# A change to a kernel

A Trainium2 kernel in raw Bass. Each change is traced through the code before it is run; then its result is given, and at the end why.

## The inputs

From the reference program:

~~~python
D_MODEL = 1024
BATCH = 1
SEQ = 256
DEPTH = 1
HEAD_DIM = 64
N_HEADS_TOTAL = D_MODEL // HEAD_DIM
N_HEADS_MOBA = N_HEADS_TOTAL // 2
N_HEADS_SWA = N_HEADS_TOTAL - N_HEADS_MOBA
N_KV_SWA = 2
GQA_GROUP = N_HEADS_SWA // N_KV_SWA
MIX_WIDTH = N_HEADS_TOTAL * HEAD_DIM
MOBA_BLOCK = 256
MOBA_TOPK = 3
MOBA_QCHUNK = 16
SWA_WINDOW = 128
N_BUCKETS = 32
MAX_DISTANCE = 128
D_FF = 4 * D_MODEL
EPS = 1e-6
W_A = N_HEADS_MOBA * HEAD_DIM
W_QB = N_HEADS_SWA * HEAD_DIM
W_KVB = N_KV_SWA * HEAD_DIM
D_IN = 3 * W_A + W_QB + 2 * W_KVB
MLSTM_HEADS = 4
MLSTM_DH = 128
MLSTM_W = MLSTM_HEADS * MLSTM_DH
MLSTM_CHUNK = 128
CONV_W = 5
N_MGATES = 4 * MLSTM_HEADS
DIFF_HEADS = 4
DIFF_DH = 64
DIFF_DV = 2 * DIFF_DH
DIFF_QK_W = DIFF_HEADS * 2 * DIFF_DH
DIFF_W = DIFF_HEADS * DIFF_DV
Q_BLOCK = 128
OFF_MQ = 0
OFF_MK = OFF_MQ + MLSTM_W
OFF_MV = OFF_MK + MLSTM_W
OFF_MO = OFF_MV + MLSTM_W
OFF_MG = OFF_MO + MLSTM_W
OFF_DQ = OFF_MG + N_MGATES
OFF_DK = OFF_DQ + DIFF_QK_W
N_BRANCH = 2
def setup_inputs(seed=0):
    out = dict(first_inputs(seed))
    for name, value in second_inputs(seed + 1).items():
        if name != "x":
            out[name + "_2"] = value
    return out
def setup_inputs(seed=0):
    import zlib
    import numpy as np
    out = dict(_drawn_inputs(seed))
    spreads = {}
    factors = {'sinks': 6.57,
     'b1': 4.704,
     'b2': 8.0,
     'norm_mix_g_2': 6.773,
     'conv_b_2': 8.0,
     'mlstm_norm_g_2': 8.0,
     'diff_lam_2': 5.033,
     'diff_norm_g_2': 8.0,
     'norm_ffn_g_2': 8.0,
     'norm_f_g_2': 5.704}
    for name, (base, spread) in spreads.items():
        noise = np.random.default_rng([zlib.crc32(name.encode()), seed]).standard_normal(out[name].shape)
        drawn = base * np.exp(spread * noise) if base else spread * noise
        out[name] = __import__('jax').numpy.asarray(drawn.astype(out[name].dtype))
    for name, factor in factors.items():
        out[name] = (out[name] * factor).astype(out[name].dtype)
    return out
~~~

## The kernel

This version passes the check below. Parts that the changes do not touch are left out, as marked.

~~~python
from contextlib import ExitStack
import math
import numpy as np
import concourse.bass as bass
from concourse import mybir
ALU = mybir.AluOpType
ACT = mybir.ActivationFunctionType
AX_X = mybir.AxisListType.X
F32 = mybir.dt.float32
BF16 = mybir.dt.bfloat16
F32R = mybir.dt.float32r
P = 128
S = 256
D = 1024
NT = S // P
KD = D // P
# ... lines 17 to 24 left out
CAP = 32
D_EXP = 2048
EPS = 1e-6
BIG = 3e38
MASKED = -1e30
LAM_INIT = 0.8 - 0.6 * math.exp(-0.3 * 0)
GATE0 = 2048
DIFF0 = GATE0 + 16
SLOT = 2048
RING = 12
N_ADA0, N_WIN, N_ADA12, N_WOUT, N_W1, N_W2, N_MIX2, N_GATES2, N_UP, N_WOUT2 = 8, 9, 16, 4, 16, 16, 14, 8, 4, 4
PRELUDE = N_ADA0 + N_WIN + N_ADA12 + N_WOUT + N_W1 + N_W2 + N_MIX2 + N_GATES2 + N_UP + N_WOUT2
UNIT = 4 * SLOT
# ... lines 38 to 43 stand in the diff
G_ADA0 = 0
G_WIN = G_ADA0 + N_ADA0
G_ADA12 = G_WIN + N_WIN
G_WOUT = G_ADA12 + N_ADA12
G_MLP = G_WOUT + N_WOUT
G_MIX2 = G_MLP + N_W1 + N_W2
G_GATES2 = G_MIX2 + N_MIX2
G_UP = G_GATES2 + N_GATES2
G_WOUT2 = G_UP + N_UP
G_EXPERTS = G_WOUT2 + N_WOUT2
assert G_EXPERTS == PRELUDE
RAW = (G_MLP, G_MIX2)
SPLIT = [g for g in range(PRELUDE) if g >= G_WIN and not G_ADA12 <= g < G_WOUT and g not in RAW]
BY_POOL = [g for g in SPLIT if G_MIX2 <= g < G_UP]
BY_DVE = [g for g in SPLIT if g not in BY_POOL]
# ... lines 59 to 65 left out
C_KEEPB = C_KEEPF + S
C_DIST = C_KEEPB + S
C_ONEHOT = C_DIST + NT * S
C_MASK = C_ONEHOT + 384
C_END = C_MASK + 384
A_GAIN, A_BADA, A_B1, A_ROWS = 0, 32, 80, 112
B_CONVW, B_CONVB, B_NMIX, B_NFFN, B_MLN, B_DNG, B_ROWS = 0, 40, 48, 56, 64, 68, 69
def shape_constants():
    c = np.zeros((P, C_END), np.float32)
# ... lines 75 to 82 left out
    for t in range(NT):
        c[:, C_DIST + t * S:C_DIST + (t + 1) * S] = np.abs(t * P + p[:, None] - np.arange(S)[None, :])
    dist = S - 1 - np.arange(383)
    n = np.maximum(dist, 0)
    half = BUCKETS // 2
    large = half + (np.log(np.maximum(n, 1).astype(np.float32) / half) / math.log(128 / half) * half).astype(np.int32)
    bucket = np.where(n < half, n, np.minimum(large, BUCKETS - 1))
    c[bucket, C_ONEHOT + np.arange(383)] = 1.0
    c[:8, C_MASK:C_MASK + 383] = np.where(dist < 0, MASKED, 0.0)
    c[8:16, C_MASK:C_MASK + 383] = np.where((dist < 0) | (dist >= 128), MASKED, 0.0)
    return c
def build_program(nc, A, out, bias_scratch):
    with ExitStack() as ctx:
        def sb(name, shape, dt=F32):
# ... lines 97 to 102 stand in the diff
        arena = sb("arena", [P, ARENA])
        arena_at = nc.sbuf_base - 4 * ARENA
        wR = nc.alloc_sbuf_tensor_at("wR", [P, 2, 2, SLOT], F32R, offset=ring_at + 4 * RING_P * SLOT)
        hR = nc.alloc_sbuf_tensor_at("hR", [P, 2, KD, S], F32R, offset=ring_at + 4 * (RING_P + 4) * SLOT)
        fR = nc.alloc_sbuf_tensor_at("fR", [P, 2, 2 * MLP_HALF, S], F32R, offset=arena_at)
        expert_ring = nc.alloc_sbuf_tensor_at("expert_ring", [P, BUFFERS, UNIT], F32, offset=ring_at)
        const = sb("const", [P, C_END])
        const_at = nc.sbuf_base - 4 * C_END
        ident = const[:, C_IDENT:C_IDENT + P]
        slotrow = const[:, C_SLOTROW:C_SLOTROW + CAP]
        keepf = const[:, C_KEEPF:C_KEEPF + S]
        keepb = const[:, C_KEEPB:C_KEEPB + S]
        dist = const[:, C_DIST:C_DIST + NT * S]
        onehot = const[0:BUCKETS, C_ONEHOT:C_ONEHOT + 384]
        maskrow = const[0:HEADS, C_MASK:C_MASK + 384]
        xres = sb("xres", [P, NT, D])
        xres_at = nc.sbuf_base - 4 * NT * D
        hT = sb("hT", [P, KD, S])
        hT_at = nc.sbuf_base - 4 * KD * S
        ybuf = sb("ybuf", [P, NT, D])
        work = sb("work", [P, NT, D])
        cols = sb("cols", [P, A_ROWS + B_ROWS])
        colA = cols[:, 0:A_ROWS]
        colB = cols[:, A_ROWS:A_ROWS + B_ROWS]
        ones = sb("ones", [P, P])
        stats = sb("stats", [P, 7, 6])
        eps = sb("eps", [P, 1])
        foreseen = sb("foreseen", [P, 1])
        half_sq = sb("half_sq", [P, NT, 4])
# ... lines 132 to 138 stand in the diff
        fold = sb("fold", [P, 2, KD])
        sinkbc = sb("sinkbc", [P, 8])
        relb = sb("relb", [BUCKETS, HEADS])
        router = sb("router", [P, KD, EXPERTS])
        gain_rows = sb("gain_rows", [P, KD])
        lam = sb("lam", [P, 8])
        mgate = sb("mgate", [P, KD, 16])
        bmg = sb("bmg", [100, 1])
        def view(at, *shape):
            n = int(np.prod(shape))
            assert at + n <= ARENA, (at, shape)
            v = arena[:, at:at + n]
            if len(shape) == 2:
# ... lines 152 to 162 left out
        G1 = view(12032, D)
        G2 = view(13056, D)
        b2bc = view(14080, D)
        att_s = view(15104, HEADS, 8)
        modrow = view(15232, 3, 512)
        probs = work[:, 0, 0:768].rearrange("p (b n) -> p b n", b=2)
        probsT = work[:, 1, 0:768].rearrange("p (b n) -> p b n", b=2)
# ... lines 170 to 183 left out
        bn6 = view(16800, 16, 6)
        wg = view(9760, KD, 100)
        mixin = ybuf
        xeT = nc.alloc_sbuf_tensor_at("xeT", [P, 2, KD, GROUP * CAP], F32, offset=hT_at)
        sel = [nc.alloc_sbuf_tensor_at("sel0", [P, EXPERTS, CAP], F32, offset=arena_at + 4 * 16384),
               nc.alloc_sbuf_tensor_at("sel1", [P, EXPERTS, CAP], F32, offset=crep_at)]
        weighted = nc.alloc_sbuf_tensor_at("weighted", [P, 2, NT, 4, CAP], F32, offset=const_at + 4 * C_KEEPF)
        top_rows = nc.alloc_sbuf_tensor_at("top_rows", [P, 3, S], F32, offset=const_at + 4 * C_ONEHOT)
        left = top_rows[0:EXPERTS, 0:2, :]
        taken = top_rows[0:EXPERTS, 2, :]
        router_s = mgate[:, :, :].rearrange("p k n -> p (k n)")
        aff = router_s[:, 0:32].rearrange("p (t e) -> p t e", t=NT)
        rankc = router_s[:, 32:64].rearrange("p (t e) -> p t e", t=NT)
# ... lines 197 to 202 stand in the diff
        PS = ctx.enter_context(nc.psum_tensor("PS", [P, 8, 512], F32))
        sums = PS[:, 4:8, :].rearrange("p (t b) n -> p t (b n)", t=NT)
        loaded = [ctx.enter_context(nc.semaphore(f"loaded{i}")) for i in range(RING_P)]
        unit_loaded = [ctx.enter_context(nc.semaphore(f"unit_loaded{i}")) for i in range(BUFFERS)]
        second_loaded = [ctx.enter_context(nc.semaphore(f"second_loaded{i}")) for i in range(BUFFERS)]
        slot_rounded, slot_split_dve, slot_split_pool = sems("slot_rounded slot_split_dve slot_split_pool")
        (slots_used, ident_in, consts_in, c_in, x_in, rows_in, rows_in_pool, late_in, mg_in, ones_set, cols_turned, cols_set, bias_rows, bias_row_set,
         bias_stored, bias_in, bias_copied, c_acted, crep_set, bg_in, gfinal_in) = sems(
            "slots_used ident_in consts_in c_in x_in rows_in rows_in_pool late_in mg_in ones_set cols_turned cols_set bias_rows bias_row_set "
            "bias_stored bias_in bias_copied c_acted crep_set bg_in gfinal_in")
        modrow_set, mod_turned, modcol_set, folded, g_spread, g_ready = sems(
            "modrow_set mod_turned modcol_set folded g_spread g_ready")
        dve_chain, act_chain, pool_chain = sems("dve_chain act_chain pool_chain")
        win_out = sems("win_out_dve win_out_act")
        kswap_in, = sems("kswap_in")
        scored, logit_set, negmax_set, exp_set, probs_set, probs_turned, probsT_set, weighed = sems(
            "scored logit_set negmax_set exp_set probs_set probs_turned probsT_set weighed")
        wout_first, y1_gained = sems("wout_first y1_gained")
        w1_relu, w1_out, w2_done, half_squared, half_biased, y2_gained, x1_set, x2_set = sems("w1_relu w1_out w2_done half_squared half_biased y2_gained x1_set x2_set")
        mix_out = sems("mix_out_dve mix_out_act")
        (gate_rows, gate_rows_set, gate_ln, gate_m, gate_em, gate_cols, gate_cols_set, pads_set, wg_set,
         bmg_set, conv_set, qk_set, lam_dots, lam_exps, lam_set) = sems(
            "gate_rows gate_rows_set gate_ln gate_m gate_em gate_cols gate_cols_set pads_set wg_set "
            "bmg_set conv_set qk_set lam_dots lam_exps lam_set")
        (unit_scored, unit_read, unit_arg, unit_exp, unit_comb, unit_turned, unit_T, unit_out, raw_set,
         gates_out) = sems(
            "unit_scored unit_read unit_arg unit_exp unit_comb unit_turned unit_T unit_out raw_set gates_out")
        osig_set, gsig_set, var2_set, root2_set, factors2_set, diff_normed, mixed = sems(
            "osig_set gsig_set var2_set root2_set factors2_set diff_normed mixed")
        (logit16, negmax16, exp16, aff_set, aff_rows, best_set, left_set, taken_set, rank_set, rank_cols, sel_set, sel_rest_set,
         weighted_set, seeded, gathered, xe_out) = sems(
            "logit16 negmax16 exp16 aff_set aff_rows best_set left_set taken_set rank_set rank_cols sel_set sel_rest_set "
# ... lines 235 to 241 stand in the diff
            if n in (POST1, N2, POST2, N3):
                return 2 * (n - (n in (N2, N3))) + 2 * t + (n in (N2, N3)) + 1
            return 2 * n + t + 1
        normed, turned = sems("normed turned")
        placed = sems("placed_dve placed_act")
        act_rounded, act_split = sems("act_rounded act_split")
        att_rounded, att_split, ff_split = sems("att_rounded att_split ff_split")
        T1, T2, T3, TBRANCH, T4 = range(5)
        TMIXED = 4
        def slot(g):
            return ring[:, (g + 3) % RING_P, :]
        def arrived(eng, g):
            eng.wait_ge(loaded[g % RING_P], 16 * (g // RING_P + 1))
        def used(g):
            return g + 1
        def pieces(g):
            at = SLOT // 4 if g in BY_POOL else SLOT // 2
            return slice(0, at), slice(at, SLOT)
        def halves(g, part):
            return wR[:, SPLIT.index(g) % 2, part, :]
        def split_done(eng, g):
            by, sem = (BY_POOL, slot_split_pool) if g in BY_POOL else (BY_DVE, slot_split_dve)
            eng.wait_ge(sem, 2 * (by.index(g) + 1))
        def round_slot(eng, g):
            n = SPLIT.index(g)
            arrived(eng, g)
            if n >= 2:
                eng.wait_ge(slots_used, used(SPLIT[n - 2]))
            for piece in pieces(g):
                nc.scalar.activation(halves(g, 0)[:, piece], slot(g)[:, piece], ACT.Copy).then_inc(slot_rounded, 1)
        def residue_slot(eng, by, g):
            n = SPLIT.index(g)
            sem = slot_split_pool if g in BY_POOL else slot_split_dve
            arrived(eng, g)
            for i, piece in enumerate(pieces(g)):
                eng.wait_ge(slot_rounded, 2 * n + i + 1)
                by.tensor_tensor(halves(g, 1)[:, piece], slot(g)[:, piece], halves(g, 0)[:, piece], ALU.subtract)\
# ... lines 279 to 290 stand in the diff
            def __call__(self, instruction):
                self.n += 1
                instruction.then_inc(self.sem, 1)
                self.eng.wait_ge(self.sem, self.n)
        def qk_chunks(chunk):
            v = qkT[:, chunk:chunk + 2, :].rearrange("p m (t s) -> p (m t) s", t=NT)
            return v if chunk in (4, 6) else v[:, :, ::-1]
        def by_rows(w):
            return w.rearrange("(k p) n -> p k n", p=P)
        w_in, w_out, w_ada = by_rows(A["w_in"][0]), by_rows(A["w_out"][0]), A["w_ada"][0]
        w1, w2 = by_rows(A["w1"][0]), by_rows(A["w2"][0])
        w_in2, w_out2 = by_rows(A["w_in_2"][0]), by_rows(A["w_out_2"][0])
        up_a, up_b = by_rows(A["w_up_a_2"][0]), by_rows(A["w_up_b_2"][0])
# ... lines 304 to 307 left out
        for k in range(8):
            loads.append((slot, ada_rows[k, :, 0:SLOT]))
        for i in range(N_WIN):
            loads.append((k8, w_in[:, :, 256 * i:256 * (i + 1)]))
        for r in (1, 2):
            for k in range(8):
                loads.append((slot, ada_rows[k, :, r * SLOT:(r + 1) * SLOT]))
        for i in range(N_WOUT):
            loads.append((k8, w_out[:, :, 256 * i:256 * (i + 1)]))
        for half in range(2):
            for i in range(half * MLP_HALF, (half + 1) * MLP_HALF):
                loads.append((k8, w1[:, :, 256 * i:256 * (i + 1)]))
            for i in range(half * MLP_HALF, (half + 1) * MLP_HALF):
                loads.append((lambda g: slot(g).rearrange("p (k n) -> p k n", k=2), w2[:, 2 * i:2 * i + 2, :]))
        mix_cols = [256 * i for i in range(6)] + [DIFF0 + 256 * i for i in range(6)] + [1536, 1792]
        gate_cols0 = DIFF0 + 3 * MW
        for c in mix_cols + [gate_cols0 + 256 * i for i in range(N_GATES2)]:
            loads.append((k8, w_in2[:, :, c:c + 256]))
        for half in range(2):
            for w in (up_a, up_b):
                loads.append((lambda g: slot(g).rearrange("p (k n) -> p k n", k=4), w[:, :, 512 * half:512 * half + 512]))
        for i in range(N_WOUT2):
            loads.append((k8, w_out2[:, :, 256 * i:256 * (i + 1)]))
        assert len(loads) == PRELUDE
        block = ctx.enter_context(nc.Block())
# ... lines 333 to 339 stand in the diff
                    else:
# ... lines 341 to 367 stand in the diff
                    sp.wait_ge(final_set, 2 * t + half + 1)
                    sp.dma_start(out[0, t * P:(t + 1) * P, c], work[:, t, c]).then_inc(out_stored, 16)
            sp.wait_ge(out_stored, 16 * 2 * NT)
        @block.tensor
        def _(pe):
            def turn(out_, in_, n=P):
                return nc.tensor.transpose(out_, in_, ident[0:n, 0:n])
            def product(o, weights, tokens, still, start, stop, onto=False):
                first, second = (weights, tokens) if still == "weights" else (tokens, weights)
                nc.tensor.matmul(o, first[0], second[0], start=start, stop=False, skip_group_check=onto)
                nc.tensor.matmul(o, first[0], second[1], start=False, stop=False, skip_group_check=onto)
                return nc.tensor.matmul(o, first[1], second[0], start=False, stop=stop, skip_group_check=onto)
            def parts(g, k):
                split_done(pe, g)
                return [halves(g, part).rearrange("p (k n) -> p k n", k=k) for part in range(2)]
            def channels_out(o, w, cols, acts, ks):
                for n, (kw, ka) in enumerate(ks):
                    mm = product(o, [x[:, kw, cols] for x in w], [acts[:, part, ka, :] for part in range(2)], "weights",
                                 n == 0, n == len(ks) - 1)
                return mm
            def tokens_out(o, w, cols, t, onto=False):
                for k in range(KD):
                    mm = product(o, [x[:, k, cols] for x in w], [hR[:, part, k, t * P:(t + 1) * P] for part in range(2)],
# ... lines 391 to 393 left out
            def weights_still(g, bank):
                w = parts(g, KD)
                for m in range(2):
                    mm = channels_out(PS[:, bank, m * S:(m + 1) * S], w, slice(m * P, (m + 1) * P), hR, ALL_K)
# ... lines 398 to 408 left out
            def tokens_still(g, bank):
                w = parts(g, KD)
                for t in range(NT):
                    mm = tokens_out(PS[:, bank, t * 256:(t + 1) * 256], w, slice(0, 256), t)
                mm.then_inc(slots_used, 1)
            def turn_tile(n, src, base, t):
                pe.wait_ge(normed, 2 * n + t + 1)
                if n == TBRANCH:
# ... lines 417 to 437 left out
            for k in range(8):
                ada(G_ADA0 + k, k, 2)
                if k == 2:
                    pe.wait_ge(ident_in, 16)
                    turn_tiles(T1, work, 4)
# ... lines 443 to 448 left out
            pe.wait_ge(act_split, 2 * T1 + 2)
            for i in range(N_WIN):
# ... lines 451 to 461 left out
                else:
                    w = parts(g, KD)
                    channels_out(PS[:, 0, 0:S], w, slice(0, P), hR, ALL_K)
                    for t in range(NT):
                        mm = tokens_out(PS[:, 0, S + t * P:S + (t + 1) * P], w, slice(P, 2 * P), t)
# ... lines 467 to 523 left out
            def wout(i, t):
                bank = 4 + t if i < 2 else t
                w = parts(G_WOUT + i, KD)
                return tokens_out(PS[:, bank, 256 * (i % 2):256 * (i % 2 + 1)], w, slice(0, 256), t)
# ... lines 528 to 539 left out
            turn_tile(T2, work, 2, 0)
# ... lines 541 to 547 left out
            turn_tile(T2, work, 2, 1)
# ... lines 549 to 552 left out
            pe.wait_ge(act_split, 2 * T2 + 2)
            def mlp_out(i, t, c):
                pe.wait_ge(ff_split, i + 1)
                w = parts(g_w2(i), 2)
                for a in range(2):
                    mm = product(PS[:, 4 + 2 * t + c, :], [x[:, a, 512 * c:512 * (c + 1)] for x in w],
                                 [fR[:, part, 2 * (i % MLP_HALF) + a, t * P:(t + 1) * P] for part in range(2)],
# ... lines 560 to 579 left out
            for t in range(NT):
                turn_tile(T3, work, 0, t)
# ... lines 582 to 594 left out
            pe.wait_ge(act_split, 2 * T3 + 2)
            for i in range(N_MIX2):
                if i >= 4:
                    pe.wait_ge(mix_out[i % 2], (i - 4) // 2 + 1)
                if G_MIX2 + i in RAW:
                    continue
# ... lines 601 to 655 left out
            for u in range(2 * MH + 1):
# ... lines 657 to 660 left out
                if u < 2 * MH:
                    if u >= 2:
                        pe.wait_ge(gates_out, u - 1)
                    weights_still(G_GATES2 + u, 6 + u % 2)
                if u >= 1:
                    unit_values(u - 1)
            turn_tiles(TBRANCH, work, 0)
            pe.wait_ge(act_split, 2 * TBRANCH + 2)
            pe.wait_ge(raw_set, 8)
            pe.wait_ge(gates_out, 8)
            for i in range(N_UP):
                w = parts(G_UP + i, 4)
                for m in range(4):
                    mm = channels_out(PS[:, (4 + 2 * i) % 8 + m // 2, (m % 2) * S:(m % 2 + 1) * S], w, slice(m * P, (m + 1) * P), hR,
# ... lines 675 to 682 left out
            def wout2(i, t):
                w = parts(G_WOUT2 + i, KD)
                return tokens_out(PS[:, 4 + 2 * t + i // 2, 256 * (i % 2):256 * (i % 2 + 1)], w, slice(0, 256), t, onto=True)
            pe.wait_ge(act_split, 2 * TMIXED + 2)
# ... lines 687 to 690 left out
            wout2(3, 0).then_inc(wout2_first, 1)
            wout2(2, 1).then_inc(slots_used, 1)
            wout2(3, 1).then_inc(slots_used, 1)
            for t in range(NT):
                turn_tile(T4, work, 0, t)
# ... lines 696 to 703 left out
            mm.then_inc(logit16, 1)
# ... lines 705 to 712 left out
                mm = turn(PS[:, 0, 32 + t * EXPERTS:32 + (t + 1) * EXPERTS], taken[:, t * P:(t + 1) * P], EXPERTS)
            mm.then_inc(rank_cols, 1)
            def gather(group):
                if group == 0:
                    pe.wait_ge(sel_set, 1)
                else:
                    pe.wait_ge(sel_rest_set, 1)
                for k in range(KD):
                    o = PS[:, 2 + k // 4, (k % 4) * P:(k % 4 + 1) * P]
                    for t in range(NT):
                        mm = nc.tensor.matmul(o, work[:, t, k::KD], sel[t][:, GROUP * group:GROUP * (group + 1), :]
                                              .rearrange("p e c -> p (e c)"), start=(t == 0), stop=(t == NT - 1))
                    if k % 4 == 3:
# ... lines 726 to 734 stand in the diff
                for kind in range(4):
                    if e % GROUP == 0 and kind < 2:
                        pe.wait_ge(xe_out, 2 * (e // GROUP) + kind + 1)
                    u = UNITS_EACH * e + kind
                    for r in range(4):
# ... lines 740 to 746 stand in the diff
                                                  tile_position=(0, 32 * j))
                        if r % 2 == 1:
                            mm.then_inc(pairs_used, 1)
                if e % GROUP == GROUP - 1 and e + 1 < EXPERTS:
                    gather(e // GROUP + 1)
                    pe.wait_ge(xe_out, 2 * (e // GROUP + 2))
                pe.wait_ge(hid_set, e + 1)
                for c in range(4):
                    mm = turn(PS[:, 2, c * P:(c + 1) * P], hid[:, c::4])
                mm.then_inc(hid_turned, 1)
                pe.wait_ge(weighted_set, e + 1)
                for t in range(NT):
                    mm = turn(PS[:, 0, t * P:(t + 1) * P], weighted[:, e % 2, t, :, :].rearrange("p q c -> p (q c)"))
                mm.then_inc(selx_turned, 1)
# ... lines 761 to 774 stand in the diff
                pe.wait_ge(ye_set, e + 1)
                for t in range(NT):
                    for half in range(2):
                        mm = nc.tensor.matmul(PS[:, 4 + 2 * t + half, :], selx[64 * half:64 * half + 64, t * P:(t + 1) * P],
                                              ye[64 * half:64 * half + 64, :], start=False, stop=False,
                                              skip_group_check=True, tile_position=(64 * half, 0))
                    mm.then_inc((scattered_first, scattered)[t], 1)
        @block.vector
        def _(dve):
            V = nc.vector
            then = Chain(dve, dve_chain)
            def factor(n, t):
                dve.wait_ge(root_set, root_of(n, t))
                then(V.reciprocal(stats[:, n, 4 + t:5 + t], stats[:, n, 2 + t:3 + t]))
                return stats[:, n, 4 + t:5 + t]
            def norm_tile(n, t, src=xres):
                V.tensor_scalar(work[:, t, :], src[:, t, :], factor(n, t), None, ALU.mult).then_inc(normed, 1)
# ... lines 792 to 806 left out
            def residue_tile(n, src, t):
                tile = slice(t * P, (t + 1) * P)
                dve.wait_ge(act_rounded, 2 * n + t + 1)
                V.tensor_tensor(hR[:, 1, :, tile], src[:, :, tile], hR[:, 0, :, tile], ALU.subtract).then_inc(act_split, 1)
# ... lines 811 to 843 left out
            for i in range(N_WIN):
# ... lines 845 to 850 left out
                if i % 2:
                    continue
# ... lines 853 to 915 left out
            def spread_gain(n, bank):
                half = slice(512 * (n % 2), 512 * (n % 2) + 512)
                G, bg = (G1, G2)[n // 2], ybuf[:, n // 2, half]
# ... lines 919 to 928 left out
            first = slice(0, 512)
            dve.wait_ge(half_squared, 2)
            V.tensor_tensor(ybuf[:, :, first], PS[:, 4:6, :], G1[:, first].unsqueeze(1).to_broadcast([P, NT, 512]), ALU.mult)\
                .then_inc(y1_gained, 1)
            def first_sum(t):
                dve.wait_ge(squared, root_of(POST1, t))
                V.tensor_tensor(ybuf[:, t, 512:D], PS[:, t, :], G1[:, 512:D], ALU.mult).then_inc(y1_gained, 1)
                r = factor(POST1, t)
                dve.wait_ge(y1_gained, t + 2)
                V.scalar_tensor_tensor(xres[:, t, :], ybuf[:, t, :], r, xres[:, t, :], ALU.mult, ALU.add).then_inc(x1_set, 1)
# ... lines 939 to 969 left out
            def second_sum(t):
                for c in range(2):
                    half = slice(512 * c, 512 * (c + 1))
# ... lines 973 to 976 left out
                    V.tensor_tensor(work[:, t, half], PS[:, 4 + 2 * t + c, :], G2[:, half], ALU.mult).then_inc(y2_gained, 1)
                r = factor(POST2, t)
                dve.wait_ge(y2_gained, 2 * t + 2)
                V.scalar_tensor_tensor(xres[:, t, :], work[:, t, :], r, xres[:, t, :], ALU.mult, ALU.add).then_inc(x2_set, 1)
# ... lines 981 to 995 left out
            def gate_scans():
# ... lines 997 to 999 left out
                for part, way in ((0, 1), (32, -1)):
                    r = rows2[part:part + 4, :, :]
                    ze = zero[part:part + 4, :]
# ... lines 1003 to 1018 left out
            for i in range(N_MIX2):
# ... lines 1020 to 1024 left out
                if i % 2:
                    continue
# ... lines 1027 to 1110 left out
            def unit_stats(u):
                dve.wait_ge(raw_set, u + 1)
                for t in range(NT):
                    last = V.bn_stats(bn6[:, 8 * t + u, :], work[:, t, u * P:(u + 1) * P])
# ... lines 1115 to 1118 left out
            for u in range(2 * MH + 1):
# ... lines 1120 to 1127 left out
                if u >= 1:
                    dve.wait_ge(unit_out, u)
                    V.tensor_copy(work[:, :, (u - 1) * P:u * P], PS[:, 5, 0:S].rearrange("p (t n) -> p t n", t=NT))\
# ... lines 1131 to 1143 left out
            for t in range(NT):
                for u in range(MH):
                    n = 8 * t + u
                    w = work[:, t, u * P:(u + 1) * P]
                    last = V.tensor_scalar(w, w, mv[:, n, 0:1], bn6[:, n, 3:4], ALU.subtract, ALU.mult)
                then(last)
                V.tensor_tensor(work[:, t, 0:MW], work[:, t, 0:MW], vo[:, t, MW:2 * MW], ALU.mult).then_inc(normed, 1)
            mixT = mixin[:, :, :].rearrange("p t d -> p (t d)").rearrange("p (k s) -> p k s", k=KD)
            place(TBRANCH, 0, mixT,
                  lambda k: colB[:, B_MLN + k:B_MLN + k + 1] if k < MH else colB[:, B_DNG:B_DNG + 1], None)
            residue_act(TBRANCH, mixT)
# ... lines 1155 to 1157 left out
            for half in range(2):
                for br in range(2):
# ... lines 1160 to 1167 left out
                    dst = (hflat[:, 1024 * half:1024 * (half + 1)], work[:, half, :])[br]
                    last = V.tensor_tensor(dst, ps, gate, ALU.mult)
                then(last)
                V.tensor_tensor(hflat[:, 1024 * half:1024 * (half + 1)], hflat[:, 1024 * half:1024 * (half + 1)],
                                work[:, half, :], ALU.add).then_inc(mixed, 1)
            for half in range(2):
                ks = slice(4 * half, 4 * half + 4)
                dve.wait_ge(act_rounded, 2 * TMIXED + half + 1)
                V.tensor_tensor(hR[:, 1, ks, :], hT[:, ks, :], hR[:, 0, ks, :], ALU.subtract).then_inc(act_split, 1)
            for i in range(1, N_WOUT2):
                residue_slot(dve, V, G_WOUT2 + i)
            for t in range(NT):
                norm_tile(N4, t, sums)
                place_tile(T4, 0, hT, lambda k: colB[:, B_NFFN + k:B_NFFN + k + 1], None, t)
            dve.wait_ge(logit16, 1)
# ... lines 1183 to 1204 left out
            def gather_out(group):
                for part in range(2):
                    dve.wait_ge(gathered, 2 * group + part + 1)
                    ks = slice(4 * part, 4 * part + 4)
                    V.tensor_tensor(xeT[:, group % 2, ks, :], PS[:, 2 + part, :].rearrange("p (k n) -> p k n", k=4),
                                    gain_rows[:, ks].unsqueeze(2).to_broadcast([P, 4, GROUP * CAP]), ALU.mult)\
                        .then_inc(xe_out, 1)
            dve.wait_ge(rank_cols, 1)
# ... lines 1213 to 1223 left out
            for e in range(EXPERTS):
# ... lines 1225 to 1229 left out
                dve.wait_ge(pairs_used, 2 * (UNITS_EACH * e + 4))
# ... lines 1231 to 1237 left out
            for t in range(NT):
                last_x = PS[:, 4 + 2 * t:6 + 2 * t, :].rearrange("p b n -> p (b n)")
                r = factor(NLAST, t)
                for c in (slice(0, 512), slice(512, D)):
                    V.scalar_tensor_tensor(work[:, t, c], last_x[:, c], r, gfinal[:, c], ALU.mult, ALU.mult)\
                        .then_inc(final_set, 1)
        @block.scalar
        def _(act):
# ... lines 1246 to 1248 left out
            act.dma_start(ccol[:, :], A["c"][0].rearrange("(p k) -> p k", p=P)).then_inc(c_in, 16)
            act.dma_start(const[:, 0:P], A["shape_constants"][:, 0:P]).then_inc(ident_in, 16)
            for at, n, name in ((B_CONVB, 8, "conv_b_2"), (B_NMIX, 8, "norm_mix_g_2"),
                                (B_NFFN, 8, "norm_ffn_g_2"), (B_MLN, 4, "mlstm_norm_g_2"), (B_DNG, 1, "diff_norm_g_2")):
                act.dma_start(rowsB[at:at + n, :], A[name][0].rearrange("(c p) -> c p", p=P)).then_inc(rows_in, 16)
            def everywhere(row, n):
                return bass.AP(row.tensor, row.offset, [[0, P], [1, n]])
            def late_loads():
                act.dma_start(relb[:, :], A["rel_bias"]).then_inc(consts_in, 16)
                act.dma_start(const[:, P:C_END], A["shape_constants"][:, P:C_END]).then_inc(consts_in, 16)
                act.dma_start(sinkbc[:, :], everywhere(A["sinks"], 8)).then_inc(late_in, 16)
                act.dma_start(lambc[:, :, :].rearrange("p a d -> p (a d)"), everywhere(A["diff_lam_2"], 256))\
                    .then_inc(late_in, 16)
                act.dma_start(router[:, :, :], A["w_router_2"][0].rearrange("(k p) e -> p k e", p=P)).then_inc(late_in, 16)
                act.dma_start(gain_rows[:, :], A["norm_ffn_g_2"][0].rearrange("(p k) -> p k", p=P)).then_inc(late_in, 16)
                act.dma_start(mgate[:, :, :], w_in2[:, :, GATE0:GATE0 + 16]).then_inc(mg_in, 16)
                act.wait_ge(bmg_set, 1)
                for part, at in ((0, 0), (64, 4), (32, 8), (96, 12)):
                    act.dma_start(bmg[part:part + 4, :], A["b_mgate_2"][0, at:at + 4]
                                  .rearrange("(a b) -> a b", b=1)).then_inc(mg_in, 16)
                act.dma_start(b2bc, everywhere(A["b2"], D)).then_inc(late_in, 16)
                act.dma_start(G1, everywhere(A["norm_gains"][0, 1], D)).then_inc(late_in, 16)
                act.dma_start(G2, everywhere(A["norm_gains"][0, 3], D)).then_inc(late_in, 16)
            def root(n, t, src, junk):
                N.activation(junk[:, t, :], src[:, t, :], ACT.Square, accum_out=stats[:, n, t:t + 1]).then_inc(squared, 1)
                act.wait_ge(squared, root_of(n, t))
                N.activation(stats[:, n, 2 + t:3 + t], stats[:, n, t:t + 1], ACT.Sqrt, scale=1.0 / D, bias=eps[:, :])\
                    .then_inc(root_set, 1)
            def half_square(n, t, src):
                at = 2 * (n == POST2)
                N.activation((work if n == POST1 else ybuf)[:, t, 0:512], src, ACT.Square, accum_out=half_sq[:, t, at:at + 1]).then_inc(half_squared, 1)
                act.wait_ge(half_squared, at + t + 1)
                N.activation(half_sq[:, t, at + 1:at + 2], half_sq[:, t, at:at + 1], ACT.Identity, scale=1.0 / D,
                             bias=eps[:, :]).then_inc(half_biased, 1)
            def root_rest(n, t, src):
                at = 2 * (n == POST2)
                N.activation((work if n == POST1 else ybuf)[:, t, 512:D], src, ACT.Square, accum_out=stats[:, n, t:t + 1]).then_inc(squared, 1)
                act.wait_ge(half_biased, at + t + 1)
                act.wait_ge(squared, root_of(n, t))
                N.activation(stats[:, n, 2 + t:3 + t], stats[:, n, t:t + 1], ACT.Sqrt, scale=1.0 / D,
# ... lines 1289 to 1291 left out
            def roots(n, src, junk, ready=None):
                for t in range(NT):
                    if ready:
                        act.wait_ge(ready, t + 1)
                    root(n, t, src, junk)
            def place_tile(n, base, dst, scale, shift, t):
                tile = slice(t * P, (t + 1) * P)
# ... lines 1299 to 1303 left out
            def round_tile(n, dst, t):
                tile = slice(t * P, (t + 1) * P)
# ... lines 1306 to 1317 left out
            roots(N1, xres, work)
# ... lines 1319 to 1325 left out
            for i in range(N_WIN):
                if i + 2 < N_WIN:
                    round_slot(act, G_WIN + i + 2)
                if i % 2 == 0:
                    continue
# ... lines 1331 to 1341 left out
            bg = A["b_ada"][0]
            act.dma_start(ybuf[:, 0, :], everywhere(bg[2 * D:3 * D], D)).then_inc(bg_in, 16)
            act.dma_start(ybuf[:, 1, :], everywhere(bg[5 * D:6 * D], D)).then_inc(bg_in, 16)
# ... lines 1345 to 1380 left out
            root(N2, 0, xres, ybuf)
# ... lines 1382 to 1387 left out
            root(N2, 1, xres, ybuf)
# ... lines 1389 to 1413 left out
            root(N3, 0, xres, ybuf)
# ... lines 1415 to 1420 left out
            root(N3, 1, xres, ybuf)
# ... lines 1422 to 1425 left out
            for i in range(N_MIX2):
# ... lines 1427 to 1431 left out
                if i % 2 == 0:
                    continue
# ... lines 1434 to 1471 left out
            for u in range(2 * MH + 1):
# ... lines 1473 to 1479 left out
                if u < 2 * MH:
                    round_slot(act, G_GATES2 + u + 2)
                    act.wait_ge(slots_used, used(G_GATES2 + u))
# ... lines 1483 to 1488 left out
            for t in range(NT):
                for u in range(MH, 2 * MH):
                    n, w = 8 * t + u, work[:, t, u * P:(u + 1) * P]
# ... lines 1492 to 1494 left out
            place(TBRANCH, 0, mixT,
# ... lines 1496 to 1498 left out
                for br in range(2):
                    if half == 0:
                        round_slot(act, G_UP + 2 + br)
                    elif br == 0:
                        round_slot(act, G_WOUT2)
                    g = gT[:, 8 * br + 4 * half:8 * br + 4 * half + 4, :].rearrange("p k s -> p (k s)")
                    N.activation(g, g, ACT.Sigmoid).then_inc(gsig_set, 1)
            act.wait_ge(slots_used, used(G_UP + N_UP - 1))
            for half in range(2):
                ks = slice(4 * half, 4 * half + 4)
                act.wait_ge(mixed, half + 1)
                N.activation(hR[:, 0, ks, :], hT[:, ks, :], ACT.Copy).then_inc(act_rounded, 1)
            for g in range(G_WOUT2 + 1, G_WOUT2 + N_WOUT2):
                round_slot(act, g)
            expect(ACT.Sqrt)
            act.wait_ge(wout2_first, 1)
            root(N4, 0, sums, ybuf)
            act.wait_ge(slots_used, PRELUDE)
            root(N4, 1, sums, ybuf)
            place(T4, 0, hT, lambda k: colB[:, B_NFFN + k:B_NFFN + k + 1], None, split=False)
            expect(ACT.Exp)
            act.wait_ge(negmax16, 1)
            for t in range(NT):
                last = N.activation(aff[:, t, :], PS[:, 0, t * EXPERTS:(t + 1) * EXPERTS], ACT.Exp,
                                    bias=aff_s[:, t:t + 1], accum_out=aff_s[:, 2 + t:3 + t])
            last.then_inc(exp16, 1)
            act.wait_ge(exp16, 1)
            expect(ACT.Silu)
            for e in range(EXPERTS):
                act.wait_ge(pairs_used, 2 * (UNITS_EACH * e + 2))
                if e == 0:
                    act.wait_ge(seeded, 1)
                N.activation(silu[:, :], PS[:, 0, :], ACT.Silu).then_inc(silu_set, 1)
                if e == EXPERTS - GROUP:
                    act.wait_ge(gathered, 2 * EXPERTS // GROUP)
                    act.dma_start(gfinal, everywhere(A["norm_f_g_2"], D)).then_inc(gfinal_in, 16)
                act.wait_ge(selx_turned, e + 1)
                N.activation(selx[:, :], PS[:, 0, 0:S], ACT.Copy).then_inc(selx_ready, 1)
                act.wait_ge(pairs_used, 2 * (UNITS_EACH * e + 6))
                N.activation(ye[:, :], PS[:, 3, :], ACT.Copy).then_inc(ye_set, 1)
            expect(ACT.Sqrt)
            for t in range(NT):
                act.wait_ge((scattered_first, scattered)[t], EXPERTS)
                N.activation(ybuf[:, 1, :], PS[:, 4 + 2 * t:6 + 2 * t, :].rearrange("p b n -> p (b n)"), ACT.Square,
                             accum_out=stats[:, NLAST, t:t + 1]).then_inc(squared, 1)
                act.wait_ge(squared, 2 * NLAST + t + 1)
                N.activation(stats[:, NLAST, 2 + t:3 + t], stats[:, NLAST, t:t + 1], ACT.Sqrt, scale=1.0 / D,
                             bias=eps[:, :]).then_inc(root_set, 1)
        @block.gpsimd
        def _(pool):
            G = nc.gpsimd
            then = Chain(pool, pool_chain)
            pool.dma_start(rowsA[A_GAIN:A_GAIN + 32, :], A["norm_gains"][0].rearrange("g (c p) -> (g c) p", p=P))\
                .then_inc(rows_in_pool, 16)
            for at, n, name in ((A_BADA, 48, "b_ada"), (A_B1, 32, "b1")):
                pool.dma_start(rowsA[at:at + n, :], A[name][0].rearrange("(c p) -> c p", p=P)).then_inc(rows_in_pool, 16)
            pool.dma_start(rowsB[B_CONVW:B_CONVW + 40, :], A["conv_w_2"][0].rearrange("j (c p) -> (j c) p", p=P))\
# ... lines 1556 to 1559 left out
            for h in range(HEADS):
                src = bass.AP(bias_scratch.tensor, bias_scratch.offset + h * 384, [[1, P], [1, S]])
# ... lines 1562 to 1567 left out
            for at, row in ((0, 0), (4, 64), (8, 32), (12, 96)):
                G.tensor_copy(wg[:, :, row:row + 4], mgate[:, :, at:at + 4]).then_inc(wg_set, 1)
            pool.wait_ge(x2_set, 2)
            G.memset(zpad[:, :, 0:2], 0.0)
            G.memset(zpad[:, :, S + 2:S + 4], 0.0).then_inc(pads_set, 1)
            G.memset(rows2[0:36, :, :], 0.0).then_inc(pads_set, 1)
            pool.wait_ge(normed, 2 * T3 + 2)
            for g in BY_POOL:
                residue_slot(pool, G, g)
_INS = ["x", "c", "w_in", "w_out", "sinks", "rel_bias", "w_ada", "b_ada", "norm_gains", "w1", "b1", "w2", "b2",
        "norm_mix_g_2", "w_in_2", "b_mgate_2", "conv_w_2", "conv_b_2", "mlstm_norm_g_2", "diff_lam_2", "diff_norm_g_2",
        "w_up_a_2", "w_up_b_2", "w_out_2", "norm_ffn_g_2", "w_router_2", "w_gate_e_2", "w_up_e_2", "w_down_e_2",
        "norm_f_g_2"]
# ... lines 1581 to 1587 stand in the diff
        if name == "norm_f_g_2":
            a = a.reshape(1, D)
        arrays[f"in_{name}"] = a
        aps[name] = nc.dram_tensor(f"in_{name}", a.shape, mybir.dt.from_np(a.dtype), kind="ExternalInput").ap()
    out = nc.dram_tensor("out", (1, S, D), F32, kind="ExternalOutput").ap()
    bias_scratch = nc.dram_tensor("bias_scratch", [HEADS, 384], F32, kind="Internal").ap()
    build_program(nc, aps, out, bias_scratch)
    r = _run(nc, [arrays], core_ids=[0])
    return r.results[0]["out"]
~~~

## The check

Each version is built for the chip and then run in the instruction-level simulator with its race detector on. The run must end, and the outputs must be finite and agree with the reference within bounds. A version can fail by a data race, a semaphore race, a deadlock, NaN or inf, wrong values, a read of memory that it has not written, or a refusal by the build. The simulator fills memory that was never written with NaN and refuses most reads of bytes that still belong to an earlier tile.

## Change 1, to the kernel above

~~~diff
--- before.py
+++ after.py
@@ -38,6 +38,7 @@
 BUFFERS = 5
 FILL = (3, 4, 0, 1, 2)
 UNITS_EACH = 6
+APART = 5
 GROUP = 4
 RING_P = 6
 MLP_HALF = N_W1 // 2
@@ -97,6 +98,7 @@
             return ctx.enter_context(nc.sbuf_tensor(name, shape, dt))
         def sems(text):
             return [ctx.enter_context(nc.semaphore(n)) for n in text.split()]
+        ahead = sb("ahead", [P, 2 * SLOT])
         ring = sb("ring", [P, RING, SLOT])
         ring_at = nc.sbuf_base - 4 * RING * SLOT
         ARENA = 16896
@@ -132,7 +134,7 @@
         crep = sb("crep", [P, KD, 32])
         lambc = sb("lambc", [P, 4, HD])
         crep_at = nc.sbuf_base - 4 * 2 * 256
-        selx = sb("selx", [P, S])
+        selx = nc.alloc_sbuf_tensor_at("selx", [P, S], F32, offset=const_at + 4 * C_DIST)
         ccol = sb("ccol", [P, KD])
         cact = sb("cact", [P, KD])
         modcol = sb("modcol", [P, 3, 4, 4])
@@ -197,6 +199,10 @@
         best8 = router_s[0:EXPERTS, 64:96].rearrange("p (n m) -> p n m", n=4)
         aff_s = router_s[:, 96:104]
         gfinal = ybuf[:, 0, :]
+        ahead_y = ybuf[:, :, :].rearrange("p t d -> p (t d)")
+        ahead_x = xeT[:, 1, :, :].rearrange("p k n -> p (k n)")
+        ahead_c = const[:, C_DIST + S:C_END]
+        sixth = [ahead[:, c * D:(c + 1) * D] for c in range(4)] + [ahead_y[:, 0:D], ahead_y[:, D:2 * D], ahead_x, ahead_c]
         expert_rows = nc.alloc_sbuf_tensor_at("expert_rows", [P, 4, 512], F32, offset=xres_at)
         silu, hid, ye = expert_rows[:, 0, :], expert_rows[:, 1, :], expert_rows[:, 3, :]
         hidT = expert_rows[:, 2, :].rearrange("p (c j t) -> p c j t", c=4, j=4)
@@ -235,7 +241,7 @@
             "weighted_set seeded gathered xe_out")
         pairs_used, selx_turned, selx_ready, silu_set, hid_set, hid_turned, hidT_set, ye_set, scattered_first, scattered = sems(
             "pairs_used selx_turned selx_ready silu_set hid_set hid_turned hidT_set ye_set scattered_first scattered")
-        wout2_first, final_set, out_stored = sems("wout2_first final_set out_stored")
+        ahead_loaded, ahead_x_loaded, ahead_c_loaded, wout2_first, final_set, out_stored = sems("ahead_loaded ahead_x_loaded ahead_c_loaded wout2_first final_set out_stored")
         squared, root_set = sems("squared root_set")
         N1, POST1, N2, POST2, N3, N4, NLAST = range(7)
         def root_of(n, t):
@@ -279,12 +285,16 @@
                     .then_inc(sem, 1)
         def after(g, k=2):
             return SPLIT[SPLIT.index(g) + k]
+        def fill_of(u):
+            return u - (u > APART)
+        def unit_of(n):
+            return n + (n >= APART)
         def first_of(u):
-            return 16 * (u // BUFFERS + 1)
+            return 16 * (fill_of(u) // BUFFERS + 1)
         def halved(u):
-            return u % UNITS_EACH >= 4 or u == BUFFERS
+            return u % UNITS_EACH >= 4 or u == APART + 1
         def second_of(u):
-            return 16 * sum(halved(v) for v in range(u % BUFFERS, u + 1, BUFFERS))
+            return 16 * sum(halved(unit_of(n)) for n in range(fill_of(u) % BUFFERS, fill_of(u) + 1, BUFFERS))
         class Chain:
             def __init__(self, eng, sem):
                 self.eng, self.sem, self.n = eng, sem, 0
@@ -333,7 +343,10 @@
         @block.sync
         def _(sp):
             sp.dma_start(xres[:, :, :], A["x"][0].rearrange("(t p) d -> p t d", p=P)).then_inc(x_in, 16)
+            down = A["w_down_e_2"][0].rearrange("e (q p c) n -> e q p (c n)", q=4, p=P)
             for g, (dst, src) in enumerate(loads):
+                if g == G_GATES2 + 4:
+                    sp.dma_start(ahead[:, :], down[0, 2]).then_inc(ahead_loaded, 16)
                 if g >= RING_P:
                     if g - RING_P in SPLIT:
                         split_done(sp, g - RING_P)
@@ -341,27 +354,36 @@
                         sp.wait_ge(slots_used, used(g - RING_P))
                 sp.dma_start(dst(g), src).then_inc(loaded[g % RING_P], 16)
             gate_up = [A[n][0].rearrange("e (p h k) n -> e h p (k n)", p=P, h=2) for n in ("w_gate_e_2", "w_up_e_2")]
-            down = A["w_down_e_2"][0].rearrange("e (q p c) n -> e q p (c n)", q=4, p=P)
             for u in range(EXPERTS * UNITS_EACH):
-                e, kind, b = u // UNITS_EACH, u % UNITS_EACH, u % BUFFERS
+                e, kind, n = u // UNITS_EACH, u % UNITS_EACH, fill_of(u)
+                b = n % BUFFERS
                 if u == 0:
                     sp.wait_ge(normed, 2 * TBRANCH + 2)
                 if u == 1:
+                    sp.wait_ge(act_split, 2 * TBRANCH + 2)
+                    sp.dma_start(ahead_y, down[0, 3][:, 0:2 * D]).then_inc(ahead_loaded, 16)
                     sp.wait_ge(mixed, 2)
                 if u == 2:
                     split_done(sp, PRELUDE - 3)
                 if u == 3:
                     sp.wait_ge(slots_used, PRELUDE)
-                if u >= BUFFERS:
-                    sp.wait_ge(pairs_used, 2 * (u - BUFFERS) + (1 if halved(u) else 2))
-                if kind < 4 and not halved(u):
+                if u == APART:
+                    sp.wait_ge(logit16, 1)
+                    sp.dma_start(ahead_x, down[0, 3][:, 2 * D:3 * D]).then_inc(ahead_x_loaded, 16)
+                    sp.wait_ge(rank_cols, 1)
+                    sp.dma_start(ahead_c, down[0, 3][:, 3 * D:4 * D]).then_inc(ahead_c_loaded, 16)
+                    continue
+                if n >= BUFFERS:
+                    sp.wait_ge(pairs_used, 2 * unit_of(n - BUFFERS) + (1 if halved(u) else 2))
+                if not halved(u):
                     sp.dma_start(expert_ring[:, FILL[b], :], gate_up[kind // 2][e, kind % 2]).then_inc(unit_loaded[b], 16)
                     continue
                 for half, sem in enumerate((unit_loaded[b], second_loaded[b])):
-                    if half == 1 and u >= BUFFERS:
-                        sp.wait_ge(pairs_used, 2 * (u - BUFFERS) + 2)
-                    sp.dma_start(expert_ring[:, FILL[b], half * UNIT // 2:(half + 1) * UNIT // 2],
-                                 down[e, 2 * (kind - 4) + half]).then_inc(sem, 16)
+                    part = slice(half * UNIT // 2, (half + 1) * UNIT // 2)
+                    if half == 1 and n >= BUFFERS:
+                        sp.wait_ge(pairs_used, 2 * unit_of(n - BUFFERS) + 2)
+                    sp.dma_start(expert_ring[:, FILL[b], part], gate_up[kind // 2][e, kind % 2][:, part] if kind < 4
+                                 else down[e, 2 * (kind - 4) + half]).then_inc(sem, 16)
             for t in range(NT):
                 for half in range(2):
                     c = slice(512 * half, 512 * (half + 1))
@@ -726,9 +748,9 @@
                         mm.then_inc(gathered, 1)
             def unit_arrived(u, half):
                 if half == 0:
-                    pe.wait_ge(unit_loaded[u % BUFFERS], first_of(u))
+                    pe.wait_ge(unit_loaded[fill_of(u) % BUFFERS], first_of(u))
                 elif halved(u):
-                    pe.wait_ge(second_loaded[u % BUFFERS], second_of(u))
+                    pe.wait_ge(second_loaded[fill_of(u) % BUFFERS], second_of(u))
             gather(0)
             for e in range(EXPERTS):
                 own = slice(CAP * (e % GROUP), CAP * (e % GROUP + 1))
@@ -740,7 +762,7 @@
                         if r % 2 == 0:
                             unit_arrived(u, r // 2)
                         k = 4 * (kind % 2) + r
-                        w = expert_ring[:, FILL[u % BUFFERS], r * SLOT:(r + 1) * SLOT]
+                        w = expert_ring[:, FILL[fill_of(u) % BUFFERS], r * SLOT:(r + 1) * SLOT]
                         for j in range(4):
                             mm = nc.tensor.matmul(PS[32 * j:32 * j + 32, kind // 2, :], xeT[:, e // GROUP % 2, k, own],
                                                   w[:, 512 * j:512 * (j + 1)], start=(k == 0), stop=(k == KD - 1),
@@ -761,14 +783,20 @@
                 pe.wait_ge(hidT_set, e + 1)
                 for q in range(4):
                     u = UNITS_EACH * e + 4 + q // 2
-                    unit_arrived(u, q % 2)
-                    w = expert_ring[:, FILL[u % BUFFERS], (q % 2) * UNIT // 2:(q % 2 + 1) * UNIT // 2]\
-                        .rearrange("p (c n) -> p c n", c=4)
+                    if u == APART:
+                        w = sixth[4 * (q % 2):4 * (q % 2) + 4]
+                        pe.wait_ge(ahead_loaded, 32)
+                    else:
+                        unit_arrived(u, q % 2)
+                        w = [expert_ring[:, FILL[fill_of(u) % BUFFERS], 4 * (q % 2) * D + c * D:4 * (q % 2) * D + (c + 1) * D]
+                             for c in range(4)]
                     for c in range(4):
+                        if u == APART and q == 3 and c >= 2:
+                            pe.wait_ge((ahead_x_loaded, ahead_c_loaded)[c - 2], 16)
                         for half in range(2):
                             at = 2 * half + c % 2
                             mm = nc.tensor.matmul(PS[32 * at:32 * at + 32, 3, :], hidT[:, c, q, :],
-                                                  w[:, c, 512 * half:512 * (half + 1)], start=(q == 0 and c < 2),
+                                                  w[c][:, 512 * half:512 * (half + 1)], start=(q == 0 and c < 2),
                                                   stop=(q == 3 and c >= 2), tile_position=(0, 32 * at))
                     mm.then_inc(pairs_used, 1)
                 pe.wait_ge(selx_ready, e + 1)
@@ -1581,7 +1609,7 @@
 def kernel(**inputs):
     import concourse.bacc as _bacc
     from concourse.bass_utils import run_bass_kernel_spmd as _run
-    nc = _bacc.Bacc("TRN2", target_bir_lowering=False, num_devices=1)
+    nc = _bacc.Bacc("TRN2", target_bir_lowering=False, num_devices=1, dynamic_dma_scratch_size=1024)
     arrays, aps = {}, {}
     for name in _INS + ["shape_constants"]:
         a = shape_constants() if name == "shape_constants" else np.ascontiguousarray(inputs[name])
~~~

### Trace

1. The hunks in order.
- `APART = 5` is a new constant: expert 0's unit 5 leaves the ring.
- `ahead` is a new SBUF tensor [P, 4096] F32, 16384 bytes per partition, allocated in front of `ring`.
- `selx` becomes an alias at `const_at + 4 * C_DIST`, 256 floats.
- `ahead_y` is all of `ybuf`, `ahead_x` is `xeT[:, 1]`, `ahead_c` is `const[:, C_DIST + S:C_END]`. `sixth` lists eight D-wide pieces.
- Three semaphores are added: `ahead_loaded`, `ahead_x_loaded`, `ahead_c_loaded`.
- `fill_of`, `unit_of`, `first_of`, `halved` and `second_of` are renumbered.
- sync queue: four new DMAs for `down[0, 2]` and `down[0, 3]`, and `continue` at u = 5.
- tensor queue: `unit_arrived`, the gate/up weights and the down weights use the new numbering. Unit 5 reads `sixth`.
- `dynamic_dma_scratch_size=1024` is passed to the builder.

2. Space. `ahead` adds 16384 bytes and the removed `selx` allocation gives back 1024, so growth is 15360. The Trainium skill's SBUF page puts the DMA-descriptor scratch at 16 KiB per partition. If the argument sets bytes per partition, 16384 - 1024 = 15360 is released, exactly the growth. The full total is not formed here. `ring_at` is taken directly after `ring`, and `crep_at` directly after `lambc` and before the old `selx`, so both stay right.

3. Ring numbering. `fill_of(0..4)` = 0..4, `fill_of(6)` = 5, `fill_of(7)` = 6. Unit 6 gets b = 0 and waits for `pairs_used` >= 2 * unit_of(0) + 1 = 1, then 2 for its second half. `first_of(6)` = 16 * (5 // 5 + 1) = 32, which is the second load on `unit_loaded[0]`. `second_of(6)` sums `halved(unit_of(0))` = halved(0) = 0 and `halved(unit_of(5))` = halved(6) = 1, giving 16. Unit 4 has b = 4 and is halved: `second_of(4)` = 16. Unit 10 has n = 9, b = 4, kind 4, halved, and waits for `pairs_used` >= 2 * unit_of(4) + 1 = 9. Unit 4's first pair brings the count to 9. Its second half waits for 10, and `second_of(10)` = 32. A late one, u = 95 with 16 experts: n = 94, b = 4, waiting on unit_of(89) = 90, consistent by the same rule. The numbering closes.

4. Unit 6 on its halved path. `kind < 4` selects `gate_up[0][1, 0][:, part]`, with halves of UNIT // 2 = 4096 columns. The consumer calls `unit_arrived(u, r // 2)` at r = 0 and 2, matching columns 0 and 4096. Correct.

5. Widths of `sixth`. `ahead` holds q = 2, four pieces of 1024. `ahead_y` is 2 * 1024 and receives `down[0, 3][:, 0:2 * D]`. `ahead_x` is KD * GROUP * CAP = 8 * 4 * 32 = 1024. `ahead_c` is (512 - 256) + 384 + 384 = 1024. For u = 5, q = 2 picks pieces 0..3 and q = 3 picks 4..7. The wait of 32 on `ahead_loaded` is the sum of its only two DMAs, so both have landed in full. c = 2 waits for the x piece and c = 3 for the c piece. All reads name written bytes.

6. Is `ahead_c` over live bytes? It covers `top_rows`, `onehot`, `maskrow` and the second half of `dist`. `taken` is last read by the transposes whose final `mm` increments `rank_cols`, and the DMA waits for that. The writers of `left` and the readers of `dist` stand in lines left out. `weighted` covers 512 floats from C_KEEPF and ends at C_DIST, so it touches neither `selx` nor `ahead_c`.

7. `selx` over the first half of `dist`: the scalar engine writes it after `selx_turned` >= e + 1, which PE reaches after the previous expert's scatter reads. This is the handshake it had before, so reuse between experts holds.

8. Is `ahead_x` over live bytes? `hT` is read by the router matmuls, and `logit16` is incremented by the last of them. The DMA waits for it. The next writer of `xeT[:, 1]` is `gather_out(1)`, which waits for `gathered` from PE at the end of e = 3. PE completes its matmuls in order, so expert 0's unit 5 has been read. No conflict.

9. Is `ahead_y` over live bytes? The SP queue issues `sp.dma_start(ahead_y, down[0, 3][:, 0:2 * D])` after `act_split` >= 2 * TBRANCH + 2 = 8. `mixT` is `mixin` = `ybuf`, and that count shows its rounding and residue reads are over. The earlier contents are dead at this point.

10. Who touches `ybuf` between this load and unit 5's read? The scalar queue, later in the program, still has `act.wait_ge(wout2_first, 1)`, `root(N4, 0, sums, ybuf)`, `act.wait_ge(slots_used, PRELUDE)` and `root(N4, 1, sums, ybuf)`. `root` issues `N.activation(junk[:, t, :], src[:, t, :], ACT.Square, ...)` with junk = `ybuf`. So `ybuf[:, 0, :]` and `ybuf[:, 1, :]` are both overwritten in full with squares of the `sums` rows. No hunk changes these calls.

11. Does some wait order the DMA against those writes? The DMA signals only `ahead_loaded`. Its sole waiter is PE at q = 2 and q = 3 of unit 5, after `hidT_set` of expert 0. `wout2_first` comes from PE at the output projection, which needs `act_split` and the W_out slots, none of which depends on `ahead_loaded`. Later SP loads do not vouch for it either: the SP loads issued after it are waited for only by PE, in the expert loop, which comes after the N4 squares. The DMA write and the ScalarE write to the same bytes are therefore unordered.

12. Could a lucky schedule hide it? If the load lands first, which is likely, the squares replace `down[0, 3]` pieces 0 and 1, and expert 0 multiplies by wrong weights. If it lands later, the data is right but the overlap is still unordered. PE's read comes after the junk writes through the N4 chain, so only the DMA/ScalarE pair is open.

13. Remaining places. `gfinal` is loaded into `ybuf[:, 0, :]` at e = EXPERTS - GROUP, after `gathered`, long after unit 5. The NLAST squares into `ybuf[:, 1, :]` come later still. The first `ahead` load goes to fresh bytes with no other user. `tile_position` and operand shapes are unchanged, since `w[c][:, 512 * half:...]` is again [P, 512]. No deadlock appears: `logit16` and `rank_cols` depend on no unit from 5 on.

14. Weighing. The one fault is the `ahead_y` load against the N4 junk squares in `ybuf`, present on every schedule. The race detector should report it before any output is compared. Wrong values would be the fallback, and a refusal over space is a lesser risk because the growth matches the freed scratch. The forecast is a data race.

Verdict before the run: it fails with a data race (chance of passing: 4 in 100).

### Result

The version failed with a data race.

~~~text
RaceCondition: Single-core race (core 0)
WRITE(ybuf) without proper synchronization with prior op WRITE(ybuf) that updates ahead_loaded to 32, but this WRITE only waited on ahead_loaded >= 16. The prior op is SDMA packets on HWDGE queue of SP (qSPDynamicHW) engines 0,1,2,3,4,5,6,7,8,9,10,11,12,13,14,15 (#102 on engine 0).
Prior Instruction I-260 :  SP DMACopy wait:S[act_split]>=8 out=[dt.float32@ybuf_set:[[2048, 128], [1, 2048]]] in=[dt.float32@in_w_down_e_2_set+1572864:[[4096, 128], [1, 2048]]] queue=qSPDynamicHW mode=Copy oob_is_err=True cce_op=AluOpType.bypass single_packet=False ant_dge_precooked=True  update:S[ahead_loaded]+=16
Current Instruction I-8798 : ACT Activation wait:S[wout2_first]>=1 out=[dt.float32@ybuf_set:[[2048, 128], [1, 1024]], dt.float32@stats_set+30:[[42, 128], [1, 1]]] in=[dt.float32@PS_set+2048:[[4096, 128], [1, 1024]], 0, 1, 0] func=ActivationFunctionType.Square  update:S[squared]++1
~~~

## Trying a fix

Steps 10 and 11 found this fault. I-260 is the `ahead_y` load, which takes `ahead_loaded` to 32; I-8798 is the N4 `Square` into `ybuf`, waiting only for `wout2_first`. The repair must put the load after both squares; `logit16` and `rank_cols`, already awaited, do so.

~~~diff
--- before.py
+++ after.py
@@ -361,6 +361,4 @@
                     sp.wait_ge(normed, 2 * TBRANCH + 2)
                 if u == 1:
-                    sp.wait_ge(act_split, 2 * TBRANCH + 2)
-                    sp.dma_start(ahead_y, down[0, 3][:, 0:2 * D]).then_inc(ahead_loaded, 16)
                     sp.wait_ge(mixed, 2)
                 if u == 2:
@@ -372,4 +370,5 @@
                     sp.dma_start(ahead_x, down[0, 3][:, 2 * D:3 * D]).then_inc(ahead_x_loaded, 16)
                     sp.wait_ge(rank_cols, 1)
+                    sp.dma_start(ahead_y, down[0, 3][:, 0:2 * D]).then_inc(ahead_loaded, 16)
                     sp.dma_start(ahead_c, down[0, 3][:, 3 * D:4 * D]).then_inc(ahead_c_loaded, 16)
                     continue
~~~

The router matmuls behind `logit16` need the N4 roots, so both squares precede the moved load, and it cannot be overwritten before unit 5. `ahead_loaded` still ends at 32, and `rank_cols` needs no unit from 5 on, so no deadlock follows. Space is unchanged. The remaining risk is a hidden second fault: left-out lines may still use `ybuf`, or the parts of `dist` and `top_rows` under `selx` and `ahead_c`. That is the smaller weight. Chance of passing: 82 in 100.

The patched version passed the check.

The run confirms that the moved load is ordered after both squares; the version was not run on a chip. The patch cures the fault, but `logit16` alone would order it; `rank_cols` adds more. It gives up the load's early start during the mixing. "must put the load after both squares" is too strong: junk outputs in another free buffer would also do. That nothing overwrites the load before unit 5 rested partly on left-out lines.

## Why change 1 failed

An SP DMA's write and another engine's write to the same bytes need waits that order one after the other, directly or through other engines; the rule comes from the message and the Trainium skill's DMA page, which makes the full completion count the proof that a load has landed. Before the change no printed DMA targeted `ybuf` between the mixing and `gfinal`, so the junk rows were free. A chip would be harmed too: squares over a landed load give expert 0 wrong weights (not run).

The trace in hindsight. The forecast before the run was right. Steps 10 and 11 decided it, by finding the N4 junk output in `ybuf` and the missing waiter on `ahead_loaded`.

A false detail, without effect: step 8 puts `gathered` "from PE at the end of e = 3"; `gather(e // GROUP + 1)` stands after expert 3's gate and up units, before `pe.wait_ge(hid_set, e + 1)` and its down units. PE order still protects unit 5's read.

Step 6 rested on left-out lines for `left` and `dist`. Step 2 guessed the unit of the scratch argument; that this version built and ran shows that the space sufficed. The patched version moves one load and keeps the aliases and the numbering of steps 3 to 8, and the check accepts them.

To carry over. When a prefetch is placed in a buffer thought idle, list every access to it that may still be pending at the load and every write up to the read, including throwaway outputs such as the `junk` of an accumulating `activation`, and find the wait that orders each against the DMA. A junk write that comes after the load and before the read destroys the data even when it is ordered.
